# A change to a kernel

A Trainium2 kernel in raw Bass. Each change is traced through the code before it is run; then its result is given, and at the end why.

## The inputs

From the reference program:

~~~python
D_MODEL = 1024
BATCH = 1
SEQ = 1024
DEPTH = 2
N_META = 16
GRID_W = 64
N_MIXERS = 3
RMS_EPS = 1e-6
NA_HEADS = 16
NA_HEAD_DIM = D_MODEL // NA_HEADS
WIN_H = 8
WIN_W = 16
COL_QBLOCK = WIN_W
COL_KBLOCK = 2 * WIN_W
GQA_Q_HEADS = 16
GQA_KV_HEADS = 4
GQA_HEAD_DIM = D_MODEL // GQA_Q_HEADS
Q_BLOCK = 128
ROPE_THETA = 10000.0
ML_HEADS = 4
ML_QK_DIM = D_MODEL // (2 * ML_HEADS)
ML_V_DIM = D_MODEL // ML_HEADS
ML_CHUNK = 64
FFN_RAW = -(-8 * D_MODEL // 3)
FFN_HIDDEN = -(-FFN_RAW // 256) * 256
kernel_name = 'hybrid_natten_gqa_mlstm_encoder'
_drawn_inputs = setup_inputs
def setup_inputs(seed: int = 0) -> dict:
    key = jax.random.key(seed)
    ks = jax.random.split(key, 24)
    f32 = jnp.float32
    n_a = len(range(0, DEPTH, N_MIXERS))
    n_b = len(range(1, DEPTH, N_MIXERS))
    n_c = len(range(2, DEPTH, N_MIXERS))
    def w(k, shape, fan_in):
        return jax.random.normal(k, shape, f32) * (fan_in ** -0.5)
    def gain(k, shape):
        return 1.0 + 0.05 * jax.random.normal(k, shape, f32)
    gqa_cols = (GQA_Q_HEADS + 2 * GQA_KV_HEADS) * GQA_HEAD_DIM
    ml_cols = 2 * ML_HEADS * ML_QK_DIM + 2 * ML_HEADS * ML_V_DIM + 4 * ML_HEADS
    ib = 0.1 * jax.random.normal(ks[15], (n_c, 2, ML_HEADS), f32)
    fb = jnp.linspace(3.0, 6.0, ML_HEADS, dtype=f32) + 0.1 * jax.random.normal(ks[16], (n_c, 2, ML_HEADS), f32)
    c_gate_bias = jnp.stack([ib[:, 0], fb[:, 0], ib[:, 1], fb[:, 1]], axis=1)
    return {
        'x': jax.random.normal(ks[0], (BATCH, SEQ, D_MODEL), f32),
        'meta_tokens': jax.random.normal(ks[1], (N_META, D_MODEL), f32),
        'norm_mix': gain(ks[2], (DEPTH, D_MODEL)),
        'norm_ffn': gain(ks[3], (DEPTH, D_MODEL)),
        'norm_final': gain(ks[4], (D_MODEL,)),
        'a_w_qkv': w(ks[5], (n_a, D_MODEL, 3 * D_MODEL), D_MODEL),
        'a_rel_bias': 0.5 * jax.random.normal(ks[6], (n_a, NA_HEADS, 2 * WIN_H - 1, 2 * WIN_W - 1), f32),
        'a_meta_bias': 0.1 * jax.random.normal(ks[7], (n_a, NA_HEADS, N_META), f32),
        'a_w_o': w(ks[8], (n_a, D_MODEL, D_MODEL), D_MODEL),
        'b_w_qkv': w(ks[9], (n_b, D_MODEL, gqa_cols), D_MODEL),
        'b_q_norm': gain(ks[10], (n_b, GQA_HEAD_DIM)),
        'b_k_norm': gain(ks[11], (n_b, GQA_HEAD_DIM)),
        'b_w_o': w(ks[12], (n_b, D_MODEL, D_MODEL), D_MODEL),
        'c_w_in': w(ks[13], (n_c, D_MODEL, ml_cols), D_MODEL),
        'c_gate_bias': c_gate_bias,
        'c_out_norm': gain(ks[14], (n_c, ML_HEADS * ML_V_DIM)),
        'c_w_o': w(ks[17], (n_c, ML_HEADS * ML_V_DIM, D_MODEL), ML_HEADS * ML_V_DIM),
        'ffn_w1': w(ks[18], (DEPTH, D_MODEL, FFN_HIDDEN), D_MODEL),
        'ffn_w3': w(ks[19], (DEPTH, D_MODEL, FFN_HIDDEN), D_MODEL),
        'ffn_w2': w(ks[20], (DEPTH, FFN_HIDDEN, D_MODEL), FFN_HIDDEN),
    }
def setup_inputs(seed=0):
    import zlib
    import numpy as np
    out = dict(_drawn_inputs(seed))
    spreads = {}
    factors = {'norm_mix': 3.271, 'a_meta_bias': 8.0, 'b_q_norm': 8.0, 'b_k_norm': 8.0}
    for name, (base, spread) in spreads.items():
        noise = np.random.default_rng([zlib.crc32(name.encode()), seed]).standard_normal(out[name].shape)
        drawn = base * np.exp(spread * noise) if base else spread * noise
        out[name] = __import__('jax').numpy.asarray(drawn.astype(out[name].dtype))
    for name, factor in factors.items():
        out[name] = (out[name] * factor).astype(out[name].dtype)
    return out
~~~

## The kernel

This version passes the check below. Parts that the changes do not touch are left out, as marked.

~~~python
from contextlib import ExitStack
import numpy as np
import concourse.bass as bass
from concourse import mybir
from concourse.alu_op_type import AluOpType as ALU
F32 = mybir.dt.float32
F32R = mybir.dt.float32r
BF16 = mybir.dt.bfloat16
ACT = mybir.ActivationFunctionType
AX = mybir.AxisListType
P = 128
D = 1024
KC = D // P
GRID = 1024
# ... lines 15 to 17 left out
CW = 348
TP = NB * CW
BANKS = [(NB, CW), (2, 512)]
TOK = [TP, GRID]
# ... lines 22 to 24 left out
CB = 16
NJ = COLS // CB
WIN_R, WIN_C = 8, 16
WC = 32
K0 = [0, 8, 24, 32]
E0 = [16, 8, 8, 0]
WR = 12
SN = (WR + 1) * WC
KN = (ROWS + 2) * COLS
HD = 64
NH = 16
NPAIR = NH // 2
TILES = 18
VF = 5
FILL_AT = [3, 3, 2] * 3
O_FILL = [14, 15, 16, 17, 19, 20, 22]
PV_AT = [2, 5, 7, 8]
X_BANK = [6, 4]
OUTS = 4
F_BANK = [(6, 7), (5, 2), (0, 1), (3, 4)]
HID = 2816
FIT = HID // (2 * P)
# ... lines 47 to 50 left out
QB = 512
NBP = GH * GRID // (2 * QB)
KT = 9
STEPS = NBP * KT
# ... lines 55 to 59 left out
NT = [QB, QB, TP - GRID]
# ... lines 61 to 69 left out
LAG = 2
# ... lines 71 to 76 stand in the diff
    es = ExitStack()
    with es:
        def sem(name):
            return es.enter_context(nc.semaphore(name))
        def sb(name, shape, dt, stack=None):
            return (stack or es).enter_context(nc.sbuf_tensor(name, shape, dt))
        oh_spill = nc.dram_tensor("oh_spill", (P, KC, TP), F32, kind="Internal").ap()
        ol_spill = nc.dram_tensor("ol_spill", (P, KC, TP), F32, kind="Internal").ap()
        h_spill = nc.dram_tensor("h_spill", (P, KC, TP), F32, kind="Internal").ap()
        o_spill = nc.dram_tensor("o_spill", (P, KC, TP), F32, kind="Internal").ap()
        bias_rows = nc.dram_tensor("bias_rows", (NH, CB, ARR, EW), F32, kind="Internal").ap()
        PS = es.enter_context(nc.psum_tensor("PS", [P, 8, 512], F32))
        D0, D1 = 0, 3
        OB = (5, 3)
        wraw = sb("wraw", [P, 2, 512], F32)
        wh = sb("wh", [P, 2, 512], F32R)
        wl = sb("wl", [P, 2, 512], F32R)
        rstd = sb("rstd", [P, TP], F32)
        ssq = sb("ssq", [P, TP], F32)
        ident = sb("ident", [P, P], F32)
# ... lines 97 to 103 stand in the diff
        sst = sb("sst", [P, 9], F32)
        with ExitStack() as st:
# ... lines 106 to 115 left out
        uh = sb("uh", [P, KC, TP], F32R)
        ul = sb("ul", [P, KC, TP], F32R)
        with ExitStack() as st_h:
            h = sb("h", [P, KC, TP], F32, st_h)
# ... lines 120 to 135 stand in the diff
                ol = sb("ol", [P, KC, TP], F32R, st)
            with ExitStack() as st:
                yh = sb("yh", [P, KC, TP], F32R, st)
                yl = sb("yl", [P, KC, TP], F32R, st)
                at0 = sb("at0", [P, 2, TP], F32, st)
# ... lines 141 to 148 stand in the diff
            q2 = sb("q2", [P, 2, TW], F32, st)
# ... lines 150 to 190 left out
        def taken(i):
            return 4 * (i // 3) + i % 3 + 1 + (i % 3 == 2)
# ... lines 193 to 203 left out
        s_wrd = sem("weight_ready")
        s_un = sem("unit_multiplied")
        s_df = sem("group_read")
# ... lines 207 to 212 left out
        s_ssq = sem("squares_summed")
# ... lines 214 to 225 left out
        s_silu = sem("silu_made")
        s_gh = sem("g_hi_made")
        s_gr = sem("g_ready")
        s_hsp = sem("h_spilled")
# ... lines 230 to 240 left out
        def tile_tokens(i):
            return bass.ds(2 * P * (i // 2) + i % 2, P, step=2)
# ... lines 243 to 249 stand in the diff
        w_kv = w_qkv_b[:, :, NH * HD:].rearrange("p k (s c) -> p k s c", s=2)
        w_o = [kview(A["a_w_o"][0]), kview(A["b_w_o"][0])]
        w_1 = [kview(A["ffn_w1"][l]) for l in range(2)]
        w_3 = [kview(A["ffn_w3"][l]) for l in range(2)]
        w_2 = [kview(A["ffn_w2"][l]) for l in range(2)]
# ... lines 255 to 270 left out
        s_th = sem("t_copied")
# ... lines 272 to 314 left out
        s_sr = sem("silu_scaled")
        s_grcp = sem("gqa_sums_inverted")
# ... lines 317 to 322 stand in the diff
            def fetch(n, slot, src):
                if not (isinstance(n, int) and n < 2):
                    sp.wait_ge(s_wrd, n - 1)
                if len(src.shape) == 4:
                    dst = wraw[:, slot, :].rearrange("p (k s c) -> p k s c", s=2, c=HD)
                    sp.dma_start(dst[:, :, 0, :], src[:, :, 0, :]).then_inc(s_rawk[slot], 16)
                    sp.dma_start(dst[:, :, 1, :], src[:, :, 1, :]).then_inc(s_raw[slot], 16)
# ... lines 330 to 332 left out
            def fetch_chunk(n, w, c0):
                for j in range(2):
                    fetch(n + j, j, w[:, 4 * j:4 * j + 4, bass.ds(c0, P)])
# ... lines 336 to 342 left out
            def fetch_ffn(l):
                fetch_up(U_FF[l], l, 0)
                with sp.Fori(0, FIT - 1) as i:
# ... lines 346 to 351 stand in the diff
            def load_bias(p):
                if p < 2:
                    sp.wait_ge(s_brow, 16 * CB)
                else:
                    sp.wait_ge(s_bm, 34 * (p - 1))
# ... lines 357 to 416 left out
            for m in range(2):
                fetch_chunk(U_WO[1] + 2 * m, w_o[1], P * m)
            for g in range(NG):
# ... lines 420 to 426 stand in the diff
                sp.dma_start(out_g[:, CB * (i // 2):CB * (i // 2) + CB, :]
                             .rearrange("r (c z) d -> z r c d", z=2)[i % 2],
                             fin[:, i % OUTS, :]).then_inc(s_out[i % OUTS], 16)
            for stored in s_out:
                sp.wait_ge(stored, 16 * 8 // OUTS)
        @block.gpsimd
        def _(po):
# ... lines 434 to 442 left out
            def split_pair(n, half, w=512, kv=None):
                if kv is not None:
                    for k_loaded in s_rawk:
                        po.wait_ge(k_loaded, 16 * (kv + 1))
                split(n, 0, half + 1, w)
                split(n + 1, 1, half + 1, w)
            def split_ffn(l):
                n0 = U_FF[l]
                with po.Fori(0, 4) as i:
                    split_pair(2 * i + n0, i + n0 // 2)
                with po.Fori(0, FIT - 1) as i:
                    for q in range(4):
                        split_pair(16 * i + (n0 + 8 + 2 * q), 8 * i + (n0 // 2 + 4 + q))
                    for q in range(4):
# ... lines 457 to 462 stand in the diff
            def split_unit(n):
                split(n, n % 2, n // 2 + 1)
            nc.gpsimd.memset(vt[:, :, :], 0.0).then_inc(s_zero, 1)
            po.wait_ge(s_pad, 3)
            for n in range(4):
                split_unit(n)
            po.wait_ge(s_hsp, 16 * KC)
# ... lines 470 to 576 left out
            for g in range(NG):
                for s in range(STEPS):
# ... lines 579 to 582 left out
                    if n == 0 and kt == KT - 1:
                        split_pair(U_WO[1], U_WO[1] // 2)
                    if s in L_AT and g + 1 < NG:
                        po.wait_ge(s_pacc, PADD * n + min(kt, PADD))
# ... lines 587 to 593 stand in the diff
                nb, cw = BANKS[l]
                pe.wait_ge(s_wrd, n + 1)
                for i, k in enumerate(ks_):
                    w0 = P * (k % 4)
# ... lines 598 to 606 left out
                if done:
                    mm.then_inc(s_un, 1)
            def dense(n, set_, xh, xl, need, l=0):
                pe.wait_ge(s_df, need)
                for j in range(2):
                    unit(n + j, j, set_, xh, xl, range(4 * j, 4 * j + 4), j == 0, j == 1, l)
# ... lines 613 to 628 stand in the diff
                    mm = nc.tensor.matmul(PS[:, set_ + c, 0:cw], w, x[:, c * cw:(c + 1) * cw],
                                          start=True, stop=True)
                return mm
            def spread_first():
                pe.wait_ge(s_rs, 1)
                for i in range(9):
                    n = P if i < 8 else TP - GRID
                    mm = nc.tensor.matmul(PS[:, D1 + i // 4, P * (i % 4):P * (i % 4) + n],
                                          ssv[:, i:i + 1].to_broadcast([P, P]), ident[:, 0:n],
                                          start=True, stop=True)
                mm.then_inc(s_st, 1)
            def stat(k):
# ... lines 641 to 646 stand in the diff
                def up(n, g, first=0):
                    for b in range(2):
                        for q, set_ in ((0, D0), (1, D1)):
                            if first and not b and not q:
                                dense_of_new_u(n, 2 * l + 1, g - 2, l)
                                continue
# ... lines 653 to 659 stand in the diff
                up(ub, gb, 1)
                with pe.Fori(0, FIT // 2) as i:
# ... lines 662 to 1002 left out
            for s in range(NG * STEPS - LAG, NG * STEPS):
# ... lines 1004 to 1012 stand in the diff
            mm.then_inc(s_st, 1)
# ... lines 1014 to 1026 left out
        def _(act):
            def squares(k, m, buf, sem_, need):
                act.wait_ge(sem_, need)
                if m >= 2:
                    act.wait_ge(s_acc, (KC - 1) * (k - 1) + m - 1)
                t = TOK[k // 3]
                nc.scalar.activation(buf[:, m % 2, 0:t], h[:, m, 0:t], ACT.Square).then_inc(s_sq, 1)
                if k == 4:
                    nc.scalar.activation(hg[:, m, :], h[:, m, 0:GRID], ACT.Copy,
                                         scale=gains[:, 4, m:m + 1]).then_inc(s_hg, 1)
                if k < 4:
                    if k == 2 and m >= 6:
                        act.wait_ge(s_un, U_FF[0] + 168 + KC)
                    nc.scalar.activation(u_hi[k][:, m, 0:t], h[:, m, 0:t], ACT.Copy,
                                         scale=gains[:, k, m:m + 1]).then_inc(s_uh, 1)
            def root(k):
                act.wait_ge(s_df, G_ST[k] + 1)
                t = TOK[k // 3]
                nc.scalar.activation(ssq[:, 0:t], rstd[:, 0:t], ACT.Sqrt).then_inc(s_rt, 1)
            def ffn(l):
                gb = G_FF[l]
                def up(g, par):
                    for b in range(2):
# ... lines 1050 to 1066 stand in the diff
                    for m in range(OR):
                        act.dma_start(oraw[:, m, 0:GRID], o_spill[:, m, 0:GRID]).then_inc(s_old[m], 16)
                for m in range(KC):
                    act.dma_start(h[:, m, :], h_spill[:, m, :]).then_inc(s_hld, 16)
                for m in range(KC if l else 0):
                    act.wait_ge(s_old[m % OR], 16 * (m // OR + 1))
                    nc.scalar.activation(oh[:, m, 0:TOK[l]], oraw[:, m % OR, 0:TOK[l]], ACT.Copy).then_inc(s_oh, 1)
# ... lines 1074 to 1283 left out
            for s in range(NG * STEPS):
# ... lines 1285 to 1299 left out
                if g + 1 < NG:
                    if at_ in H_AT:
                        hi_part(g + 1, (g + 1) % 2, H_AT.index(at_))
# ... lines 1303 to 1309 stand in the diff
            act.wait_ge(s_rs, 5)
            for i in range(8):
# ... lines 1312 to 1314 left out
                nc.scalar.activation(fin[:, i % OUTS, 0:512], PS[:, F_BANK[i % 4][0], :], ACT.Copy,
                                     scale=ssv[:, i:i + 1]).then_inc(s_fca, 1)
        @block.vector
        def _(dve):
            def add_square(k, m, buf):
                t = TOK[k // 3]
                dve.wait_ge(s_sq, KC * (k - 1) + m + 1)
                if m == 0:
                    ins = nc.vector.tensor_copy(ssq[:, 0:t], buf[:, 0, 0:t])
                else:
                    dve.wait_ge(s_acc, (KC - 1) * (k - 1) + m)
                    ins = nc.vector.tensor_tensor(ssq[:, 0:t], ssq[:, 0:t], buf[:, m % 2, 0:t], ALU.add)
                ins.then_inc(s_ssq if m == KC - 1 else s_acc, 1)
                if k < 4:
                    dve.wait_ge(s_uh, KC * k + m + 1)
                    nc.vector.scalar_tensor_tensor(u_lo[k][:, m, 0:t], h[:, m, 0:t], gains[:, k, m:m + 1],
                                                   u_hi[k][:, m, 0:t].bitcast(F32), op0=ALU.mult,
                                                   op1=ALU.subtract).then_inc(s_ur, 1)
# ... lines 1333 to 1342 left out
            def rsqrt(k, buf):
                dve.wait_ge(s_st, k + 1)
                l = k // 3
                nb, cw = BANKS[l]
                nc.vector.tensor_scalar(banks(rstd[:, 0:TOK[l]], l), PS[:, D1:D1 + nb, 0:cw], 1.0 / D, EPS,
                                        ALU.mult, ALU.add).then_inc(s_df, 1)
                if k == 2:
                    dve.wait_ge(s_df, G_GQ)
                    for j in range(3):
                        rows = slice(32 * j, 32 * j + 32)
                        nc.vector.tensor_scalar(epsx[rows, 0:NT[j]], rstd[rows, QB * j:QB * j + NT[j]], EPS, None,
                                                ALU.mult).then_inc(s_vx, 1)
                dve.wait_ge(s_rt, k + 1)
                refine(rstd[:, 0:TOK[l]], ssq[:, 0:TOK[l]], buf[:, 0, 0:TOK[l]], k).then_inc(s_rs, 1)
                dve.wait_ge(s_rs, k + 1)
# ... lines 1358 to 1362 left out
            def ffn(l):
                ub, gb = U_FF[l], G_FF[l]
                (nb, cw), tok = BANKS[l], slice(0, TOK[l])
                def up(n, g, k, par):
                    for b in range(2):
                        a3 = banks(at[l][:, b, tok], l)
                        dve.wait_ge(s_un, n + (4 * b + 2))
                        dve.wait_ge(s_gr, k + b)
                        nc.vector.tensor_tensor(a3, PS[:, D0:D0 + nb, 0:cw], banks(rstd[:, tok], l),
                                                ALU.mult).then_inc(s_df, 1)
                        dve.wait_ge(s_silu, k + (b + 1))
                        nc.vector.tensor_tensor(at[l][:, b, tok], at[l][:, b, tok], rstd[:, tok], ALU.mult).then_inc(s_sr, 1)
                        dve.wait_ge(s_sr, k + (b + 1))
# ... lines 1376 to 1382 stand in the diff
                        if m == 0:
                            dve.wait_ge(s_df, g)
                        add_to_h(m, D1 if m % 2 else D0, s_un, n + (m + 1), l)
# ... lines 1386 to 1392 left out
                dve.wait_ge(s_df, gb + 124)
                for m in range(KC):
                    add_to_h(m, D1 if m % 2 else D0, s_un, ub + 168 + m + 1, l)
# ... lines 1396 to 1403 stand in the diff
                    tok = slice(0, TOK[l])
                    nc.vector.tensor_tensor(ol[:, m, tok], oraw[:, m % OR, tok], oh[:, m, tok].bitcast(F32),
                                            ALU.subtract).then_inc(s_or, 1)
# ... lines 1407 to 1714 left out
            sum_rest(NBP * NG - 1)
# ... lines 1716 to 1722 stand in the diff
            refine(ssv[:, 0:8], ssy[:, 0:8], sst[:, 0:8], 4).then_inc(s_rs, 1)
# ... lines 1724 to 1786 left out
~~~

## The check

Each version is built for the chip and then run in the instruction-level simulator with its race detector on. The run must end, and the outputs must be finite and agree with the reference within bounds. A version can fail by a data race, a semaphore race, a deadlock, NaN or inf, wrong values, a read of memory that it has not written, or a refusal by the build. The simulator fills memory that was never written with NaN and refuses most reads of bytes that still belong to an earlier tile.

## Change 1, to the kernel above

~~~diff
--- before.py
+++ after.py
@@ -71,6 +71,14 @@
 PADD = 5
 DADD = 3
 ARR, EW = 23, 48
+OPS = 18
+SUMS = 8
+RAWS = 6
+A22, A11, A21, A12, S3 = range(5)
+ROLES = [[(0, 1, 2, 3, 4), (1, 4, 2, 5, 3)], [(0, 1, 2, 3, 4), (5, 0, 2, 4, 1)]]
+DOWN = [(5, 2, 4, 0), (3, 5, 2, 1)]
+TAIL = (0, 4, 3, 5)
+QBANK = [(0, 1, 2, 7), (5, 3, 6, 4)]
 def banks(ap, l=0):
     return ap.rearrange("p (b c) -> p b c", b=BANKS[l][0])
 def build(nc, A, C, out):
@@ -97,7 +105,6 @@
         ones = sb("ones", [P, P], F32)
         gains = sb("gains", [P, 5, KC], F32)
         gnb = sb("gnb", [P, 2], F32)
-        graw = sb("graw", [5 * KC, P], F32)
         ssx = sb("ssx", [P, 9], F32)
         ssv = sb("ssv", [P, 9], F32)
         ssy = sb("ssy", [P, 9], F32)
@@ -120,16 +127,28 @@
             with ExitStack() as st:
                 xt = sb("xt", [P, 9, D], F32, st)
                 sq_in = sb("sq_in", [P, 2, TP], F32, st)
+                graw = sb("graw", [5 * KC, P], F32, st)
             with ExitStack() as st:
                 with ExitStack() as st2:
+                    sqf1 = sb("sqf1", [P, 2, GRID], F32, st2)
+                at1 = sb("at1", [P, 2, GRID], F32, st)
+                with ExitStack() as st2:
                     fin = sb("fin", [P, OUTS, D], F32, st2)
-                at1 = sb("at1", [P, 2, TP], F32, st)
-                gh_odd = sb("gh_odd", [P, 2, TP], F32R, st)
-                gl_odd = sb("gl_odd", [P, 2, TP], F32R, st)
-                gh_even = sb("gh_even", [P, 2, TP], F32R, st)
-                gl_even = sb("gl_even", [P, 2, TP], F32R, st)
-                sqf1 = sb("sqf1", [P, 2, TP], F32, st)
-                hg = sb("hg", [P, KC, GRID], F32, st)
+                with ExitStack() as st2:
+                    bsum = sb("bsum", [P, 4, 4, 512], F32, st2)
+                ghs = sb("ghs", [P, 2, GRID], F32R, st)
+                gls = sb("gls", [P, 2, GRID], F32R, st)
+                u3 = sb("u3", [P, 512], F32, st)
+                c22 = sb("c22", [P, 512], F32, st)
+                wh2 = sb("wh2", [P, 512], F32R, st)
+                wl2 = sb("wl2", [P, 512], F32R, st)
+                upraw = sb("upraw", [P, RAWS - 2, 512], F32, st)
+                with ExitStack() as st2:
+                    hg = sb("hg", [P, KC, GRID], F32, st2)
+                    ghl = sb("ghl", [P, 2, GRID], F32R, st2)
+                    gll = sb("gll", [P, 2, GRID], F32R, st2)
+                tsh = sb("tsh", [P, 3, 4, 512], F32R, st)
+                tsl = sb("tsl", [P, 3, 4, 512], F32R, st)
             with ExitStack() as st:
                 oraw = sb("oraw", [P, OR, TP], F32, st)
                 oh = sb("oh", [P, KC, TP], F32R, st)
@@ -141,8 +160,22 @@
                 sqf0 = sb("sqf0", [P, 2, TP], F32, st)
             at, sq_ffn, sq_wo = [at0, at1], [sqf0, sqf1], [sqf0, oraw]
             u_hi, u_lo = [uh, yh, uh, uh], [ul, yl, ul, ul]
-            gh = [[uh[:, 6:8, :], uh[:, 4:6, :]], [gh_even, gh_odd]]
-            gl = [[ul[:, 6:8, :], ul[:, 4:6, :]], [gl_even, gl_odd]]
+            gh = [uh[:, 6:8, :], uh[:, 4:6, :]]
+            gl = [ul[:, 6:8, :], ul[:, 4:6, :]]
+            g2h, g2l = [ghs, ghl], [gls, gll]
+            s1, u2 = ssq[:, 0:512], ssq[:, 512:1024]
+            rb = [wraw[:, 0, :], wraw[:, 1, :]] + [upraw[:, i, :] for i in range(RAWS - 2)]
+            wh3, wl3 = [wh[:, 0, :], wh[:, 1, :], wh2[:, :]], [wl[:, 0, :], wl[:, 1, :], wl2[:, :]]
+            b12, b11, b22, b21 = (bsum[:, i, :, :] for i in range(4))
+            t3h, t3l = uh[:, 0:4, 512:1024], ul[:, 0:4, 512:1024]
+            t_hi = [tsh[:, 0, :, :], tsh[:, 1, :, :], t3h, tsh[:, 2, :, :]]
+            t_lo = [tsl[:, 0, :, :], tsl[:, 1, :, :], t3l, tsl[:, 2, :, :]]
+            t_sum = [b11, b22, b12, b21]
+            def block_of_u(t, j, n):
+                return t[:, 4 * j:4 * j + 4, 512 * n:512 * n + 512]
+            operands = [(t_hi[3], t_lo[3]), (block_of_u(uh, 0, 0), block_of_u(ul, 0, 0)), (t_hi[1], t_lo[1]),
+                        (t_hi[0], t_lo[0]), (t_hi[2], t_lo[2]), (block_of_u(uh, 1, 0), block_of_u(ul, 1, 0)),
+                        (block_of_u(uh, 1, 1), block_of_u(ul, 1, 1))]
         with ExitStack() as st:
             keys = sb("keys", [P, 2, KN], F32, st)
             vals = sb("vals", [P, TP], F32, st)
@@ -243,7 +276,10 @@
         U_NA, U_WO, U_FF, U_GQ = 0, [48, 264], [64, 280], 240
         G_NA, G_GQ = 1, 167
         G_WO, G_FF = [25, G_GQ], [34, G_GQ + 9]
-        G_ST = [0, 33, 166, G_FF[1] - 1, G_FF[1] + 132]
+        G_ST = [0, 33, 166, G_FF[1] - 1, G_FF[1] + 10]
+        U_S, ITS = U_FF[1] + 8, FIT - 2
+        U_L = U_S + OPS * ITS
+        K1 = 2 * FIT
         def kview(ap):
             return ap.rearrange("(k p) c -> p k c", p=P)
         w_qkv, w_qkv_b = kview(A["a_w_qkv"][0]), kview(A["b_w_qkv"][0])
@@ -317,6 +353,25 @@
         s_pacc = sem("gqa_p_added_by_pool")
         s_dacc = sem("gqa_p_added_by_dve")
         s_sum = sem("gqa_sums_done")
+        s_hgt = sem("u_of_ffn1_made")
+        s_tt = sem("u_block_sum_made")
+        s_tbh = sem("u_block_sum_hi_made")
+        s_tl = sem("u_block_sum_ready")
+        s_xr = [sem(f"up_raw{i}_loaded") for i in range(RAWS)]
+        s_wsum = sem("weight_block_sum_made")
+        s_xhi = sem("product_weight_hi_made")
+        s_snap = sem("first_product_copied")
+        s_u2 = sem("two_products_added")
+        s_u3 = sem("three_products_added")
+        s_c22 = sem("block22_made")
+        s_c21 = sem("block21_made")
+        s_c12 = sem("block12_made")
+        s_c11 = sem("block11_read")
+        s_b22 = sem("gated_block22_made")
+        s_ar = sem("gate_row_scaled")
+        s_gm = sem("gated_row_made")
+        s_dn = sem("down_unit_multiplied")
+        s_ha = sem("down_unit_added")
         block = es.enter_context(nc.Block())
         @block.sync
         def _(sp):
@@ -346,6 +401,53 @@
                     fetch_up(16 * i + (U_FF[l] + 8), l, i + 1)
                     fetch_down(16 * i + (U_FF[l] + 16), l, i)
                 fetch_down(U_FF[l] + 168, l, FIT - 1)
+            def fetch_products():
+                w = [w_1[1], w_3[1]]
+                def block_of(r, need, q, it, b, j):
+                    sp.wait_ge(s_wrd, need)
+                    sp.dma_start(rb[r].rearrange("p (k c) -> p k c", c=P),
+                                 w[q][:, 4 * j:4 * j + 4, bass.ds(2 * P * it + P * b, P)]).then_inc(s_xr[r], 16)
+                def down(r, need, it, d):
+                    sp.wait_ge(s_wrd, need)
+                    sp.dma_start(rb[r].rearrange("p (k c) -> p k c", c=2 * P),
+                                 w_2[1][:, bass.ds(2 * it, 2), 2 * P * d:2 * P * d + 2 * P]).then_inc(s_xr[r], 16)
+                def first(n, it):
+                    r = ROLES[0][0]
+                    block_of(r[A22], n - 7, 0, it, 1, 1)
+                    block_of(r[A11], n - 4, 0, it, 0, 0)
+                    block_of(r[A21], n - 3, 0, it, 1, 0)
+                    block_of(r[A12], n - 2, 0, it, 0, 1)
+                def rest(n, i):
+                    r, d = ROLES[0][1], DOWN[0]
+                    down(d[3], n + 3, i, 3)
+                    down(d[1], n + 4, i, 1)
+                    down(d[2], n + 5, i, 2)
+                    block_of(r[A22], n + 7, 1, i + 1, 1, 1)
+                    block_of(r[A12], n + 8, 1, i + 1, 0, 1)
+                    block_of(r[A21], n + 9, 1, i + 1, 1, 0)
+                    block_of(r[A11], n + 10, 1, i + 1, 0, 0)
+                for b in (1, 0):
+                    fetch_chunk(U_FF[1] + 4 * (1 - b), w_1[1], P * b)
+                    fetch_chunk(U_FF[1] + 4 * (1 - b) + 2, w_3[1], P * b)
+                sp.wait_ge(s_wrd, U_S)
+                sp.wait_ge(s_tl, 3)
+                first(U_S, 1)
+                down(DOWN[0][0], U_S, 0, 0)
+                with sp.Fori(0, ITS - 1) as i:
+                    rest(OPS * i + U_S, i)
+                    first(OPS * i + (U_S + OPS), i + 2)
+                    down(DOWN[0][0], OPS * i + (U_S + OPS), i + 1, 0)
+                rest(U_L - OPS, ITS - 1)
+                first(U_L, ITS + 1)
+                r, d = ROLES[1][1], DOWN[1]
+                block_of(r[A22], U_L, 1, ITS + 1, 1, 1)
+                block_of(r[A11], U_L + 3, 1, ITS + 1, 0, 0)
+                block_of(r[A21], U_L + 4, 1, ITS + 1, 1, 0)
+                block_of(r[A12], U_L + 5, 1, ITS + 1, 0, 1)
+                for j, need in enumerate((7, 10, 11, 12)):
+                    down(d[j], U_L + need, ITS, j)
+                for j, need in enumerate((14, 14, 15, 16)):
+                    down(TAIL[j], U_L + need, ITS + 1, j)
             def fetch_wo(l, m0=0):
                 with sp.Fori(m0, KC) as m:
                     fetch_chunk(2 * m + U_WO[l], w_o[l], P * m)
@@ -420,7 +522,7 @@
                 sp.wait_ge(s_gob, 2 * NBP * (g + 1))
                 sp.dma_start(o_spill[:, 2 * g:2 * g + 2, 0:GRID], ob2[:, :, :]).then_inc(s_osp, 16)
             fetch_wo(1, 2)
-            fetch_ffn(1)
+            fetch_products()
             for i in range(8):
                 sp.wait_ge(s_fca, i + 1)
                 sp.wait_ge(s_fcb, i + 1)
@@ -457,6 +559,40 @@
                         split_pair(16 * i + (n0 + 16 + 2 * q), 8 * i + (n0 // 2 + 8 + q), 2 * P)
                 with po.Fori(0, 4) as i:
                     split_pair(2 * i + (n0 + 168), i + (n0 // 2 + 84), 2 * P)
+            def split_products():
+                def sum_of(dst, x, y, op, c):
+                    nc.gpsimd.tensor_tensor(rb[dst], rb[x], rb[y], op).then_inc(s_wsum, 1)
+                    po.wait_ge(s_wsum, c)
+                def lo(o, c, r):
+                    po.wait_ge(s_xhi, c + o)
+                    nc.gpsimd.tensor_tensor(wl3[(o + 1) % 3], rb[r], wh3[(o + 1) % 3].bitcast(F32),
+                                            ALU.subtract).then_inc(s_wrd, 1)
+                def quad(o, c, s, r, loads):
+                    lo(o, c, r[A22])
+                    lo(o + 1, c, r[A11])
+                    po.wait_ge(s_xr[r[A21]], loads)
+                    sum_of(r[S3], r[A11], r[A21], ALU.subtract, s + 1)
+                    sum_of(r[A21], r[A21], r[A22], ALU.add, s + 2)
+                    sum_of(r[A11], r[A21], r[A11], ALU.subtract, s + 3)
+                    lo(o + 2, c, r[A11])
+                    lo(o + 3, c, r[A21])
+                    lo(o + 4, c, r[S3])
+                    lo(o + 5, c, r[A12])
+                    po.wait_ge(s_wrd, U_S + c + o + 5)
+                    sum_of(r[A12], r[A12], r[A11], ALU.subtract, s + 4)
+                    lo(o + 6, c, r[A12])
+                with po.Fori(0, ITS) as i:
+                    quad(1, OPS * i, SUMS * i, ROLES[0][0], 48 * i + 16)
+                    for j in range(4):
+                        lo(8 + j, OPS * i, DOWN[0][j])
+                    quad(12, OPS * i, SUMS * i + 4, ROLES[0][1], 48 * i + 48)
+                c, s = OPS * ITS, SUMS * ITS
+                quad(1, c, s, ROLES[1][0], 16 * 28)
+                quad(8, c, s + 4, ROLES[1][1], 16 * 29)
+                for j in range(4):
+                    lo(15 + j, c, DOWN[1][j])
+                for j in range(4):
+                    lo(19 + j, c, TAIL[j])
             def split_wo(l):
                 with po.Fori(1, KC) as i:
                     split_pair(2 * i + U_WO[l], i + U_WO[l] // 2)
@@ -587,7 +723,9 @@
                         lo_part(g + 1, L_AT.index(s))
                         po.wait_ge(s_gql, 5 * (g + 1) + L_AT.index(s) + 1)
             split_wo(1)
-            split_ffn(1)
+            for q in range(4):
+                split_pair(U_FF[1] + 2 * q, U_FF[1] // 2 + q)
+            split_products()
         @block.tensor
         def _(pe):
             def unit(n, slot, set_, xh, xl, ks_, first, last, l=0, ur=None, done=True, mixed=False):
@@ -613,16 +751,16 @@
             def chunks(t):
                 return [t[:, k, :] for k in range(KC)]
             uhc, ulc = chunks(uh), chunks(ul)
-            def dense_of_new_u(n, k, need, l=0):
+            def dense_of_new_u(n, k, need, l=0, set_=D0):
                 if need:
                     pe.wait_ge(s_df, need)
                 xh, xl = chunks(u_hi[k]), chunks(u_lo[k])
-                unit(n, 0, D0, xh, xl, range(0, 4), True, False, l, KC * k)
+                unit(n, 0, set_, xh, xl, range(0, 4), True, False, l, KC * k)
                 if k:
                     stat(k)
                 else:
                     spread_first()
-                unit(n + 1, 1, D0, xh, xl, range(4, 8), False, True, l, KC * k)
+                unit(n + 1, 1, set_, xh, xl, range(4, 8), False, True, l, KC * k)
             def spread(set_, w, x, l=0):
                 nb, cw = BANKS[l]
                 for c in range(nb):
@@ -641,6 +779,88 @@
                 pe.wait_ge(s_ssq, k)
                 pe.wait_ge(s_df, G_ST[k])
                 spread(D1, ones[:, :], ssq[:, :], k // 3).then_inc(s_st, 1)
+            def ffn_of_products():
+                ub, gb = U_FF[1], G_FF[1]
+                dense_of_new_u(ub, 3, gb - 2, 1, 5)
+                dense(ub + 2, D1, uhc, ulc, gb, 1)
+                dense(ub + 4, 5, uhc, ulc, gb + 1, 1)
+                pe.wait_ge(s_gm, 1)
+                dense(ub + 6, D1, uhc, ulc, gb + 1, 1)
+                def product(n, o, j, bank, first):
+                    pe.wait_ge(s_wrd, n + o)
+                    (xh, xl), a, b = operands[j], wh3[(o + 1) % 3], wl3[(o + 1) % 3]
+                    for k in range(4):
+                        for ti, (w, x) in enumerate(((a, xh), (a, xl), (b, xh))):
+                            mm = nc.tensor.matmul(PS[:, bank, :], w[:, P * k:P * k + P], x[:, k, :],
+                                                  start=(first and k == 0 and ti == 0),
+                                                  stop=(k == 3 and ti == 2), skip_group_check=True)
+                    mm.then_inc(s_un, 1)
+                def quad(n, o, t, banks_, adds=None):
+                    a, b, c, d = banks_
+                    if adds is not None:
+                        pe.wait_ge(s_ha, adds + 7)
+                    product(n, o, 0, d, True)
+                    if adds is not None:
+                        pe.wait_ge(s_ha, adds + 8)
+                    product(n, o + 1, 1, a, True)
+                    product(n, o + 2, 2, b, True)
+                    product(n, o + 3, 3, c, True)
+                    pe.wait_ge(s_u2, t)
+                    product(n, o + 4, 4, b, False)
+                    pe.wait_ge(s_snap, t)
+                    product(n, o + 5, 5, a, False)
+                    pe.wait_ge(s_c22, t)
+                    product(n, o + 6, 6, c, False)
+                def down(n, o, d, g, at_, sets):
+                    pe.wait_ge(s_wrd, n + o)
+                    a, b = wh3[(o + 1) % 3], wl3[(o + 1) % 3]
+                    for j in range(2):
+                        m = 2 * d + j
+                        sets(m)
+                        set_ = at_[j]
+                        for k in range(2):
+                            w0 = 2 * P * k + P * j
+                            xh, xl = g2h[g][:, k, :], g2l[g][:, k, :]
+                            for ti, (w, x) in enumerate(((a, xh), (a, xl), (b, xh))):
+                                for e in range(2):
+                                    mm = nc.tensor.matmul(PS[:, set_ + e, :], w[:, w0:w0 + P],
+                                                          x[:, 512 * e:512 * e + 512],
+                                                          start=(k == 0 and ti == 0), stop=(k == 1 and ti == 2))
+                        mm.then_inc(s_un if j else s_dn, 1)
+                def loop_sets(i):
+                    def sets(m):
+                        if m >= 2:
+                            pe.wait_ge(s_ha, 8 * i + (m - 1))
+                    return sets
+                def last_sets(m):
+                    if m == 0:
+                        pe.wait_ge(s_silu, K1 + 2 * (ITS + 2))
+                    elif m == 1:
+                        pe.wait_ge(s_c21, 2 * (ITS + 1))
+                    else:
+                        pe.wait_ge(s_ha, 8 * ITS + m - 1)
+                def tail_sets(m):
+                    if m < 2:
+                        pe.wait_ge(s_ha, 8 * ITS + 7 + m)
+                    else:
+                        pe.wait_ge(s_df, gb + 1 + m)
+                pe.wait_ge(s_tl, 4)
+                with pe.Fori(0, ITS) as i:
+                    n = OPS * i + U_S
+                    pe.wait_ge(s_silu, 2 * i + (K1 + 2))
+                    quad(n, 1, 2 * i + 1, QBANK[0])
+                    pe.wait_ge(s_gr, 2 * i + (K1 + 2))
+                    for d in range(4):
+                        down(n, 8 + d, d, 0, (3, 5), loop_sets(i))
+                    quad(n, 12, 2 * i + 2, QBANK[1], 8 * i)
+                pe.wait_ge(s_silu, K1 + 2 * (ITS + 1))
+                quad(U_L, 1, 2 * ITS + 1, QBANK[0])
+                quad(U_L, 8, 2 * ITS + 2, QBANK[1])
+                for d in range(4):
+                    down(U_L, 15 + d, d, 0, (D0, D1), last_sets)
+                pe.wait_ge(s_gr, 2 * K1)
+                for d in range(4):
+                    down(U_L, 19 + d, d, 1, (D0, D1), tail_sets)
             def ffn(l):
                 ub, gb = U_FF[l], G_FF[l]
                 fh, fl = chunks(u_hi[2 * l + 1]), chunks(u_lo[2 * l + 1])
@@ -653,7 +873,7 @@
                             dense(n + 4 * b + 2 * q, set_, fh, fl, g + (2 * b + q - 1), l)
                 def down(n, g, k, par):
                     pe.wait_ge(s_gr, k)
-                    xh, xl = [gh[l][par][:, b, :] for b in range(2)], [gl[l][par][:, b, :] for b in range(2)]
+                    xh, xl = [gh[par][:, b, :] for b in range(2)], [gl[par][:, b, :] for b in range(2)]
                     for m in range(KC):
                         pe.wait_ge(s_df, g + (m - 1))
                         unit(n + m, m % 2, D1 if m % 2 else D0, xh, xl, range(2), True, True, l)
@@ -1004,9 +1224,9 @@
                 p_v(s)
             p_sums(NBP * NG - 1)
             proj_out(1)
-            ffn(1)
+            ffn_of_products()
             pe.wait_ge(s_ssq, 4)
-            pe.wait_ge(s_df, G_FF[1] + 132)
+            pe.wait_ge(s_df, G_FF[1] + 10)
             for i in range(8):
                 mm = nc.tensor.matmul(PS[:, 4, i:i + 1], ssq[:, tile_tokens(i)], ones[:, 0:1],
                                       start=True, stop=True)
@@ -1050,17 +1270,130 @@
                         act.wait_ge(s_df, g + (2 * b + 1))
                         nc.scalar.activation(at[l][:, b, 0:TOK[l]], at[l][:, b, 0:TOK[l]], ACT.Silu).then_inc(s_silu, 1)
                         act.wait_ge(s_df, g + (2 * b + 2))
-                        nc.scalar.activation(gh[l][par][:, b, 0:TOK[l]], at[l][:, b, 0:TOK[l]], ACT.Copy).then_inc(s_gh, 1)
+                        nc.scalar.activation(gh[par][:, b, 0:TOK[l]], at[l][:, b, 0:TOK[l]], ACT.Copy).then_inc(s_gh, 1)
                 up(gb, 0)
                 with act.Fori(0, FIT // 2) as i:
                     for s in range(2):
                         up(24 * i + (gb + 4 + 12 * s), 1 - s)
                 for m in range(KC):
                     squares(2 * l + 2, m, sq_ffn[l], s_df, gb + 125 + m)
-                    if l == 0:
-                        act.dma_start(h_spill[:, m, :], h[:, m, :]).then_inc(s_hsp, 16)
-                if l == 0:
-                    root(2)
+                    act.dma_start(h_spill[:, m, :], h[:, m, :]).then_inc(s_hsp, 16)
+                root(2)
+            def ffn_of_products():
+                gb = G_FF[1]
+                def silu(b):
+                    nc.scalar.activation(at1[:, b, :], at1[:, b, :], ACT.Silu).then_inc(s_silu, 1)
+                def block_hi(i):
+                    nc.scalar.activation(t_hi[i], t_sum[i], ACT.Copy).then_inc(s_tbh, 1)
+                def hi(n, o, r):
+                    act.wait_ge(s_un, n + (o - 3))
+                    nc.scalar.activation(wh3[(o + 1) % 3], rb[r], ACT.Copy).then_inc(s_xhi, 1)
+                def loaded(r, load):
+                    act.wait_ge(s_xr[r], 16 * load)
+                def snap(n, o, bank):
+                    act.wait_ge(s_un, n + o)
+                    nc.scalar.activation(s1, PS[:, bank, :], ACT.Copy).then_inc(s_snap, 1)
+                def g_hi(b, c, g):
+                    act.wait_ge(s_gm, c)
+                    nc.scalar.activation(g2h[g][:, b, :], at1[:, b, :], ACT.Copy).then_inc(s_gh, 1)
+                def gate(c, b):
+                    act.wait_ge(s_ar, c)
+                    silu(b)
+                def first_quad(n, i, s, l22, l11, l12):
+                    r = ROLES[0][0]
+                    loaded(r[A22], l22)
+                    hi(n, 1, r[A22])
+                    loaded(r[A11], l11)
+                    hi(n, 2, r[A11])
+                    act.wait_ge(s_tl, 4)
+                    act.wait_ge(s_un, n - 7)
+                    g_hi(1, 2 * i + 1, 0)
+                    act.wait_ge(s_wsum, s + 3)
+                    hi(n, 3, r[A11])
+                    g_hi(0, 2 * i + 2, 0)
+                    hi(n, 4, r[A21])
+                    hi(n, 5, r[S3])
+                    snap(n, 2, QBANK[0][0])
+                    loaded(r[A12], l12)
+                    hi(n, 6, r[A12])
+                    act.wait_ge(s_wsum, s + 4)
+                    hi(n, 7, r[A12])
+                act.wait_ge(s_ssq, 3)
+                for k in range(KC):
+                    for e in range(2):
+                        dst = ((b11, b12), (b21, b22))[k // 4][e]
+                        nc.scalar.activation(dst[:, k % 4, :], h[:, k, 512 * e:512 * e + 512], ACT.Copy,
+                                             scale=gains[:, 3, k:k + 1]).then_inc(s_hgt, 1)
+                act.wait_ge(s_df, gb + 1)
+                silu(1)
+                for i, c in ((0, 1), (1, 3), (3, 4)):
+                    act.wait_ge(s_tt, c)
+                    block_hi(i)
+                act.wait_ge(s_df, gb + 2)
+                silu(0)
+                act.wait_ge(s_un, U_S - 1)
+                block_hi(2)
+                act.wait_ge(s_tl, 3)
+                with act.Fori(0, ITS) as i:
+                    n, s = OPS * i + U_S, SUMS * i
+                    first_quad(n, i, s, 2 * i + 1, 2 * i + 1, i + 1)
+                    d, r = DOWN[0], ROLES[0][1]
+                    loaded(d[0], 2 * i + 1)
+                    hi(n, 8, d[0])
+                    loaded(d[1], 3 * i + 2)
+                    hi(n, 9, d[1])
+                    gate(2 * i + 1, 1)
+                    loaded(d[2], 2 * i + 1)
+                    hi(n, 10, d[2])
+                    gate(2 * i + 2, 0)
+                    loaded(d[3], 2 * i + 2)
+                    hi(n, 11, d[3])
+                    loaded(r[A22], 2 * i + 2)
+                    hi(n, 12, r[A22])
+                    loaded(r[A11], 2 * i + 2)
+                    hi(n, 13, r[A11])
+                    act.wait_ge(s_wsum, s + 7)
+                    hi(n, 14, r[A11])
+                    hi(n, 15, r[A21])
+                    hi(n, 16, r[S3])
+                    snap(n, 13, QBANK[1][0])
+                    loaded(r[A12], 2 * i + 2)
+                    hi(n, 17, r[A12])
+                    act.wait_ge(s_wsum, s + 8)
+                    hi(n, 18, r[A12])
+                n, s, i = U_L, SUMS * ITS, ITS
+                first_quad(n, i, s, 19, 19, 10)
+                d, r = DOWN[1], ROLES[1][1]
+                loaded(r[A22], 19)
+                hi(n, 8, r[A22])
+                loaded(r[A11], 20)
+                hi(n, 9, r[A11])
+                gate(2 * i + 1, 1)
+                act.wait_ge(s_wsum, s + 7)
+                hi(n, 10, r[A11])
+                gate(2 * i + 2, 0)
+                hi(n, 11, r[A21])
+                hi(n, 12, r[S3])
+                snap(n, 9, QBANK[1][0])
+                loaded(r[A12], 19)
+                hi(n, 13, r[A12])
+                act.wait_ge(s_wsum, s + 8)
+                hi(n, 14, r[A12])
+                loaded(d[0], 11)
+                hi(n, 15, d[0])
+                loaded(d[1], 20)
+                hi(n, 16, d[1])
+                g_hi(1, 2 * i + 3, 1)
+                loaded(d[2], 30)
+                hi(n, 17, d[2])
+                g_hi(0, 2 * i + 4, 1)
+                loaded(d[3], 20)
+                hi(n, 18, d[3])
+                for j, load in enumerate((21, 20, 12, 21)):
+                    loaded(TAIL[j], load)
+                    hi(n, 19 + j, TAIL[j])
+                for m in range(KC):
+                    squares(4, m, sqf1, s_df, gb + 3 + m)
             def proj_out(l):
                 if l:
                     act.wait_ge(s_osp, 16 * NG)
@@ -1303,7 +1636,7 @@
                     if kt == ROW_AT[0] + 1 and bp in V_AT:
                         v_copy(g + 1, (g + 1) % 2, V_AT.index(bp))
             proj_out(1)
-            ffn(1)
+            ffn_of_products()
             nc.scalar.activation(sst[:, 8:9], ones[:, 0:1], ACT.Sqrt).then_inc(s_rt, 1)
             act.wait_ge(s_fv, 1)
             nc.scalar.activation(ssy[:, 0:8], ssv[:, 0:8], ACT.Sqrt).then_inc(s_rt, 1)
@@ -1376,7 +1709,7 @@
                         dve.wait_ge(s_un, n + (4 * b + 4))
                         nc.vector.tensor_tensor(a3, PS[:, D1:D1 + nb, 0:cw], a3, ALU.mult).then_inc(s_df, 1)
                         dve.wait_ge(s_gh, k + (b + 1))
-                        nc.vector.tensor_tensor(gl[l][par][:, b, tok], at[l][:, b, tok], gh[l][par][:, b, tok].bitcast(F32),
+                        nc.vector.tensor_tensor(gl[par][:, b, tok], at[l][:, b, tok], gh[par][:, b, tok].bitcast(F32),
                                                 ALU.subtract).then_inc(s_gr, 1)
                 def down(n, g):
                     for m in range(KC):
@@ -1396,8 +1729,123 @@
                     if m:
                         add_square(k, m - 1, sq_ffn[l])
                 add_square(k, KC - 1, sq_ffn[l])
-                if l == 0:
-                    rsqrt(k, sq_ffn[l])
+                rsqrt(k, sq_ffn[l])
+            def ffn_of_products():
+                ub, gb = U_FF[1], G_FF[1]
+                r1 = rstd[:, 0:GRID]
+                left, right = slice(0, 512), slice(512, 1024)
+                def tt(out_, x, y, op, sem_):
+                    nc.vector.tensor_tensor(out_, x, y, op).then_inc(sem_, 1)
+                def gate_row(b, c):
+                    dve.wait_ge(s_silu, K1 + c)
+                    tt(at1[:, b, :], at1[:, b, :], r1, ALU.mult, s_sr)
+                def taken(b, set_):
+                    tt(banks(at1[:, b, :], 1), PS[:, set_:set_ + 2, :], banks(r1, 1), ALU.mult, s_df)
+                def gated(b, c, set_):
+                    dve.wait_ge(s_sr, K1 + c)
+                    tt(banks(at1[:, b, :], 1), PS[:, set_:set_ + 2, :], banks(at1[:, b, :], 1), ALU.mult, s_gm)
+                def block_lo(i, c):
+                    dve.wait_ge(s_tbh, c)
+                    tt(t_lo[i], t_sum[i], t_hi[i].bitcast(F32), ALU.subtract, s_tl)
+                def g_lo(b, c, g):
+                    dve.wait_ge(s_gh, K1 + c)
+                    tt(g2l[g][:, b, :], at1[:, b, :], g2h[g][:, b, :].bitcast(F32), ALU.subtract, s_gr)
+                def sums(n, o, t, banks_):
+                    a, b, c, d = banks_
+                    dve.wait_ge(s_un, n + (o + 2))
+                    dve.wait_ge(s_snap, t)
+                    tt(u2, PS[:, b, :], s1, ALU.add, s_u2)
+                    dve.wait_ge(s_un, n + (o + 4))
+                    tt(u3[:, :], PS[:, b, :], s1, ALU.add, s_u3)
+                    dve.wait_ge(s_u3, t)
+                def gate_quad(n, o, t):
+                    a, b, c, d = QBANK[0]
+                    sums(n, o, t, QBANK[0])
+                    tt(at1[:, 1, right], PS[:, c, :], u3[:, :], ALU.add, s_c22)
+                    tt(at1[:, 1, left], u3[:, :], PS[:, d, :], ALU.subtract, s_c21)
+                    dve.wait_ge(s_c22, t)
+                    dve.wait_ge(s_c21, t)
+                    tt(at1[:, 1, :], at1[:, 1, :], r1, ALU.mult, s_ar)
+                    dve.wait_ge(s_un, n + (o + 5))
+                    tt(at1[:, 0, left], PS[:, a, :], r1[:, left], ALU.mult, s_c11)
+                    dve.wait_ge(s_un, n + (o + 6))
+                    dve.wait_ge(s_u2, t)
+                    tt(at1[:, 0, right], PS[:, c, :], u2, ALU.add, s_c12)
+                    dve.wait_ge(s_c12, t)
+                    tt(at1[:, 0, right], at1[:, 0, right], r1[:, right], ALU.mult, s_ar)
+                def gated_quad(n, o, t):
+                    a, b, c, d = QBANK[1]
+                    sums(n, o, t, QBANK[1])
+                    tt(c22[:, :], PS[:, c, :], u3[:, :], ALU.add, s_c22)
+                    tt(u3[:, :], u3[:, :], PS[:, d, :], ALU.subtract, s_c21)
+                    dve.wait_ge(s_c22, t)
+                    tt(at1[:, 1, right], at1[:, 1, right], c22[:, :], ALU.mult, s_b22)
+                    dve.wait_ge(s_c21, t)
+                    tt(at1[:, 1, left], at1[:, 1, left], u3[:, :], ALU.mult, s_gm)
+                    dve.wait_ge(s_un, n + (o + 5))
+                    tt(at1[:, 0, left], at1[:, 0, left], PS[:, a, :], ALU.mult, s_c11)
+                    dve.wait_ge(s_un, n + (o + 6))
+                    dve.wait_ge(s_u2, t)
+                    tt(u2, PS[:, c, :], u2, ALU.add, s_c12)
+                    dve.wait_ge(s_c12, t)
+                    tt(at1[:, 0, right], at1[:, 0, right], u2, ALU.mult, s_gm)
+                def down(m, set_, sem_, need, done):
+                    dve.wait_ge(sem_, need)
+                    hm = banks(h[:, m, 0:GRID], 1)
+                    tt(hm, PS[:, set_:set_ + 2, :], hm, ALU.add, done)
+                def unit_sem(n, o, e, m):
+                    return (s_un, n + (o + m // 2)) if m % 2 else (s_dn, e + (m // 2 + 1))
+                dve.wait_ge(s_un, ub + 2)
+                taken(1, 5)
+                dve.wait_ge(s_hgt, 2 * KC)
+                tt(b11, b12, b11, ALU.subtract, s_tt)
+                dve.wait_ge(s_tt, 1)
+                tt(b12, b22, b12, ALU.subtract, s_tt)
+                dve.wait_ge(s_tt, 2)
+                tt(b22, b22, b11, ALU.subtract, s_tt)
+                dve.wait_ge(s_tt, 3)
+                tt(b21, b22, b21, ALU.subtract, s_tt)
+                gate_row(1, 1)
+                dve.wait_ge(s_un, ub + 4)
+                gated(1, 1, D1)
+                for j, i in enumerate((0, 1, 3)):
+                    block_lo(i, j + 1)
+                dve.wait_ge(s_un, ub + 6)
+                taken(0, 5)
+                gate_row(0, 2)
+                block_lo(2, 4)
+                dve.wait_ge(s_un, ub + 8)
+                gated(0, 2, D1)
+                with dve.Fori(0, ITS) as i:
+                    n = OPS * i + U_S
+                    g_lo(1, 2 * i + 1, 0)
+                    g_lo(0, 2 * i + 2, 0)
+                    gate_quad(n, 1, 2 * i + 1)
+                    gate_row(1, 2 * i + 3)
+                    down(0, 3, *unit_sem(n, 8, 4 * i, 0), s_ha)
+                    gate_row(0, 2 * i + 4)
+                    for m in range(1, KC):
+                        down(m, 5 if m % 2 else 3, *unit_sem(n, 8, 4 * i, m), s_ha)
+                    dve.wait_ge(s_sr, 2 * i + (K1 + 4))
+                    gated_quad(n, 12, 2 * i + 2)
+                n, i = U_L, ITS
+                g_lo(1, 2 * i + 1, 0)
+                g_lo(0, 2 * i + 2, 0)
+                gate_quad(n, 1, 2 * i + 1)
+                gate_row(1, 2 * i + 3)
+                gate_row(0, 2 * i + 4)
+                dve.wait_ge(s_sr, 2 * i + (K1 + 4))
+                gated_quad(n, 8, 2 * i + 2)
+                g_lo(1, 2 * i + 3, 1)
+                down(0, D0, *unit_sem(n, 15, 4 * i, 0), s_ha)
+                g_lo(0, 2 * i + 4, 1)
+                for m in range(1, KC):
+                    down(m, D1 if m % 2 else D0, *unit_sem(n, 15, 4 * i, m), s_ha)
+                for m in range(KC):
+                    down(m, D1 if m % 2 else D0, *unit_sem(n, 19, 4 * i + 4, m), s_df)
+                    if m:
+                        add_square(4, m - 1, sqf1)
+                add_square(4, KC - 1, sqf1)
             def proj_out(l):
                 for m in range(KC if l else 0):
                     dve.wait_ge(s_oh, m + 1)
@@ -1716,7 +2164,7 @@
             o_part(NBP * NG - 1, 0)
             o_part(NBP * NG - 1, 1)
             proj_out(1)
-            ffn(1)
+            ffn_of_products()
             dve.wait_ge(s_st, 5)
             nc.vector.tensor_scalar(ssv[:, 0:8], PS[:, 4, 0:8], 1.0 / D, EPS, ALU.mult, ALU.add).then_inc(s_fv, 1)
             dve.wait_ge(s_rt, 6)
~~~

### Trace

1. Hunks in order:
- Constants: 18 slots a trip, 8 sums, six raw buffers, bank tuples.
- SBUF: `graw` moves behind `xt` and `sq_in`. The layer-1 overlay becomes `sqf1`, `at1`, `fin`, `bsum`, `ghs`, `gls`, `u3`, `c22`, `wh2`, `wl2`, `upraw`, `hg`/`ghl`/`gll`, `tsh`, `tsl`; views are added, on `ssq`, `uh`, `ul` among others.
- `G_ST[4]` becomes gb+10; 19 named semaphores plus six `s_xr`.
- SP: `fetch_products`. Pool: `split_products`. PE, ACT, DVE: `ffn_of_products` replaces `ffn(1)`, and `ffn` serves layer 0 only.

2. Space. `wraw`, `wh`, `wl` are 12288 bytes; `rstd`, `ssq` 8352; `ident`, `ones` 1024; `gains` 160; `gnb` 8; four statistics 144: 21976. `uh`, `ul` add 66816 and `h` 33408, giving 122200. The overlay is 8192+32768+49152 = 90112. Total 212312 against about 212,800 (the Trainium skill's SBUF page: 224 KiB less 16 KiB, about 208 KiB). Padding the small tensors to 32 bytes adds about 136. It fits, by about 350 bytes; `graw`, 512 bytes, would not have fitted in them.

3. Does the algebra hold? DVE makes b11=B12-B11 (T1), b12=B22-B12 (T3), b22=B22-T1 (T2), b21=T2-B21 (T4), each behind the `s_tt` it needs. Pool makes S3=A11-A21, S1=A21+A22, S2=S1-A11, S4=A12-S2. Products in slot order are A22·T4 (d), A11·B11 (a), S2·T2 (b), S1·T1 (c), S3·T3 onto b, A12·B21 onto a, S4·B22 onto c. Then u2=P1+P6, u3=u2+P7, C22=c+u3, C21=u3-d, C12=final c+u2, C11=a. These are Winograd's seven products. Later products use start False on a bank whose first product set every column's bit, so they add.

4. Do overlays collide? `at1` is at 0-8K. `bsum` (8-40K) holds b12, b11, b22, b21, 8K each, over `ghs`, `gls`, (`u3`,`c22`,`wh2`,`wl2`), `upraw`. SP loads `upraw` after `s_tl` 3, when b21 is read. ACT writes `wh2` after `s_tl` 3, with b22 done. `ghs` needs b12 free: `act.wait_ge(s_tl, 4)` precedes `g_hi`. `gls` and `u3` follow on DVE.
ACT writes `bsum` over the old `oraw`/`oh` after `s_ssq` 3. The last square has been read by then, and the adds imply that PE is done. `refine` in `rsqrt(3)` still uses `oraw[:,0]`, bytes 0-4096, inside `at1` and not `bsum`; `at1` is first written by later DVE work. Closed.

5. `t3h` overwrites `uh[:,0:4,512:1024]`. `block_hi(2)` waits `s_un` U_S-1, which is unit ub+6 complete; ub+7 reads chunks 4-7. The overwritten quarter is no longer an operand. Closed.

6. `ghl`/`gll` lie 32-48K in the second area, over `tsl` rows 1 and 2 (t_lo[1], t_lo[3]). `g_hi(1, 2*i + 3, 1)` needs `s_gm` 21, raised after `s_un` U_L+12. Slots 10 and 8, the last readers of those rows, are done. `hg` is written after `s_df` gb+3, a tail unit. `sqf1` reuses `at1` there too, after `s_gr` 44 freed it.

7. Raw buffers, loop trip i, n=U_S+18i:
- rb0: A22, then d3 at `s_wrd` n+3, after the S1 sum read A22.
- rb1: A11, then the next A22 at n+7, after S4 read S2.
- rb2: A21, d1 at n+4, A21 at n+9.
- rb3: A12 alone; it becomes S3 in the second quad.
- rb4: S3, then d2 at n+5, A11 at n+10.
- rb5: d0, then A12 at n+8.
The next trip's loads at n+11, n+14, n+15, n+16 and n+18 follow lo 11, sum/lo 14, lo 15, lo 16 and lo 18. Loads per trip are 2, 2, 3, 1, 2, 2, which matches 2i+1/2i+2, 48i+16, 3i+2, 48i+48 and i+1. With ITS=9 the last part expects rb0 19,20,21; rb1 19,20; rb2 28,29,30; rb3 10,11,12; rb4 19,20; rb5 19,20,21. The issue order gives just these. Each semaphore has one load in flight.

8. Split slots. `hi` waits `s_un` n+o-3, the last user of slot (o+1)%3. For o=2, U_S-1 is unit ub+6, which held `wh[:,0]`. Pool waits `s_xhi`, then raises `s_wrd` to U_S+c+o. The in-place A12 sum waits for lo(o+5); `sum_of` waits for itself, so a chained Pool read is ordered.

9. PSUM. The gate quad uses 0,1,2,7; downs use 3-4 and 5-6; the gated quad uses 5,3,6,4. Product d=4 waits `s_ha` 8i+7 (m=6 read banks 3-4), and product a=5 waits 8i+8. The next downs wait `s_gr` 2i+24, whose DVE work follows the previous gated quad. The next gate quad waits silu 2i+24, behind `s_ar` 2i and DVE's earlier reads.
Within a quad: b is rewritten after `s_u2`, a after `s_snap`, c after `s_c22`. At U_L the gated quad has no `s_ha` wait, but PE passed `s_c22` 19, after gated quad 18 on DVE's queue. Downs at 15 use 0-1 after silu 22+22 and 3-4 after `s_c21` 20. Tail sets wait `s_ha` 79, 80, then `s_df` gb+3 onward. Closed.

10. Totals. `s_gr`: 22+18+2+2=44=2·K1. `s_silu`: 22+2+18+2=44. `s_df`: gb after `rsqrt(3)`, +2 `taken`, +8 tail = gb+10. `s_dn`: 36 after the loop, with m=0 expecting 37, and the tail 41. `s_un`: 7+4+7=18 per trip, even m on `s_dn`.

11. Is `s_c11`, never waited, a hole? `at1[:,0,left]` precedes the right half's `s_ar`/`s_gm` increment on DVE, with semaphore waits between. The Trainium skill says the Vector queue is strict FIFO and the next op, if held, starts after the pipe empties. A later increment therefore covers it. The true same-engine read-after-writes (`u3`, `c22`, `u2`, `at1` after `s_sr`) have waits. `h` adds on successive trips are ordered through PE's `s_ha` waits. Closed.

12. Cycles? ACT's hi(9), `gate`, hi(10): hi(10) needs slot 7, which needs `s_c22`, which DVE gives without `gate`. DVE's `gate_row(1)` before down(0) needs gate 2i+1, which needs `s_ar`. Of DVE's adds, PE's m=2 waits only for down(0). In the last part, `g_hi` 22 precedes hi(18), which needs slot 15; DVE's gated quad needs only slots to 14. No cycle.

13. `graw` is now at the end of the input overlay. Pool zeroes `vt` at the start; the lines placing `vt` and loading `graw` are left out, so that overlap stays open. No printed line shows a collision.

14. Operand checks: each DVE op has at most one PSUM input, Pool touches only SBUF, and each matmul output is one 512-column bank. The final `fin` covers `ghs`/`gls` and the first half of `bsum`, dead by then.

15. Nothing printed fails. The riskiest new access is gated quad 20 on banks 3-6 without an `s_ha` wait, closed by `pe.wait_ge(s_c22, t)`. Residual risk is the unseen placement around `graw` and the tight space. The forecast is a pass.

Verdict before the run: it passes the check (chance of passing: 82 in 100).

### Result

The version passed the check. It also gave the right result on a Trainium2 chip.

## Why change 1 passed

A near version deadlocked:

~~~text
DeadlockException: Deadlock detected!
simulate(): machine quiescent with 23 timeline(s) still parked — deadlock:
  core 0 I-12096: parked on SemWait { wait: SyncWait { sync_type: semaphore, id: 248, ant_name: Some("gated_row_made"), wait_mode: sem_ge_imm, wait_value: Some(1), wait_reg: None }, receive_overhead_ns: 12 }
  core 0 I-15266: parked on SemWait { wait: SyncWait { sync_type: semaphore, id: 118, ant_name: Some("squares_summed"), wait_mode: sem_ge_imm, wait_value: Some(4), wait_reg: None }, receive_overhead_ns: 8 }
[cut]
~~~

From that version to this one (the hunks that bear on the fault; 9 others are left out):

~~~diff
--- before.py
+++ after.py
@@ -1316,7 +1317,7 @@
                     loaded(r[A12], l12)
                     hi(n, 6, r[A12])
-                    act.wait_ge(s_sum, s + 4)
+                    act.wait_ge(s_wsum, s + 4)
                     hi(n, 7, r[A12])
-                act.wait_ge(s_ssq, 4)
+                act.wait_ge(s_ssq, 3)
                 for k in range(KC):
                     for e in range(2):
~~~

The near version broke at the first wait of ACT's `ffn_of_products`. In the code, `add_square` raises `s_ssq` once per k, at `m == KC - 1`, for k = 1 to 4. After k = 3 it stands at 3. The fourth increment comes only from `add_square(4, KC - 1, sqf1)`, the last DVE line of this phase.

`act.wait_ge(s_ssq, 3)` is therefore reachable, and it also holds the writes to `bsum` until DVE has read the last square from `oraw`. The near version waited for 4. ACT could then neither raise `s_hgt` nor run `silu(1)`. DVE stops at `dve.wait_ge(s_hgt, 2 * KC)`, before `gated(1, 1, D1)`, so `s_gm` stays 0 and PE stops at `pe.wait_ge(s_gm, 1)`. The fourth increment lies behind all of these.

The message shows `gated_row_made` awaited at 1 (I-12096) and `squares_summed` at 4 (I-15266). It names no engines. The second wait is ACT's: the diff prints `act.wait_ge(s_ssq, 4)`, and PE's own wait for 4 comes after its wait for `s_gm` at 1, which cannot pass. The other printed repair, `s_sum` to `s_wsum`, lies behind ACT's parked wait, so this message does not test it. The deciding rule comes from the code: a wait may not need an increment that only its own successors can release.

The trace in hindsight. The forecast was right. Steps 3 to 10 carried it, with the algebra, overlays, raw-buffer loads, banks and totals. Step 4 leaned on `s_ssq` 3 for the overlay, but neither it nor step 12 counted that semaphore or asked whether the value is reachable at ACT's entry, which is the near version's fault.

Step 1 is false: "19 named semaphores plus six". The diff adds 18 named semaphores plus the six of `s_xr`.

Step 11 rested on an inference: the Vector page says the drain is "**not** a data-visibility fence", so it does not itself state that a later increment covers `s_c11`'s write. Step 13 rested on left-out lines; the pass settles the placement of `graw` for the simulator and step 2's fit for the build.

To carry over. When a new phase opens with a wait on a shared cumulative semaphore, list every increment of it in program order and confirm that the awaited value is reached without an increment that lies behind the wait, such as one by the phase's own last instruction.
